# A change to a kernel

A Trainium2 kernel in raw Bass. Each change is traced through the code before it is run; then its result is given, and at the end why.

## The inputs

From the reference program:

~~~python
D_MODEL = 1024
BATCH = 1
SEQ = 256
DEPTH = 2
N_MIXERS = 2
N_META = 16
D_FF = 2816
CONV_WIDTH = 3
HEAD_DIM = 64
V_DIM = 2 * HEAD_DIM
N_HEADS = D_MODEL // (2 * HEAD_DIM)
ROT_DIM = HEAD_DIM // 4
ROPE_THETA = 500000.0
Q_BLOCK = 128
FRONT_PAD = Q_BLOCK - N_META
N_CONV_LAYERS = (DEPTH + N_MIXERS - 1) // N_MIXERS
N_ATTN_LAYERS = DEPTH // N_MIXERS
NORM_EPS = 1e-6
SUBLN_EPS = 1e-5
NEG_INF = -1e30
DEPTH_2 = 1
HEAD_DIM_2 = 128
DSA_HEADS = 4
MOBA_HEADS = 4
IDX_HEADS = 8
IDX_DIM = 64
DSA_TOPK_MAX = 256
MOBA_BLOCK = 256
MOBA_TOPK = 3
D_FF_2 = -(-8 * D_MODEL // 768) * 256
ROPE_THETA_2 = 10000.0
EPS = 1e-6
NEG = -1e30
DSA_Q_BLOCK = 128
MOBA_Q_BLOCK = 32
DSA_W = DSA_HEADS * HEAD_DIM_2
MOBA_W = MOBA_HEADS * HEAD_DIM_2
IN_SIZES = (DSA_W, DSA_W, DSA_W, IDX_HEADS * IDX_DIM, IDX_DIM, IDX_HEADS,
            MOBA_W, MOBA_W, MOBA_W, D_MODEL, D_MODEL)
IN_W = sum(IN_SIZES)
N_MOD = 6
_drawn_inputs = setup_inputs
def setup_inputs(seed=0):
    out = dict(first_inputs(seed))
    for name, value in second_inputs(seed + 1).items():
        if name != "x":
            out[name + "_2"] = value
    return out
def setup_inputs(seed=0):
    import zlib
    import numpy as np
    out = dict(_drawn_inputs(seed))
    spreads = {}
    factors = {'attn_subln_g': 4.648,
     'ln_ffn2': 3.121,
     'b_mod_2': 3.16,
     'g_mix_norm_2': 8.0,
     'g_ffn_norm_2': 6.875,
     'g_q_dsa_2': 8.0,
     'g_k_dsa_2': 8.0,
     'g_q_moba_2': 8.0,
     'g_k_moba_2': 8.0}
    for name, (base, spread) in spreads.items():
        noise = np.random.default_rng([zlib.crc32(name.encode()), seed]).standard_normal(out[name].shape)
        drawn = base * np.exp(spread * noise) if base else spread * noise
        out[name] = __import__('jax').numpy.asarray(drawn.astype(out[name].dtype))
    for name, factor in factors.items():
        out[name] = (out[name] * factor).astype(out[name].dtype)
    return out
~~~

## The kernel

This version passes the check below. Parts that the changes do not touch are left out, as marked.

~~~python
import math
from contextlib import ExitStack
import numpy as np
import concourse.bass as bass
from concourse import mybir
F32, F32R, BF16 = mybir.dt.float32, mybir.dt.float32r, mybir.dt.bfloat16
ACT = mybir.ActivationFunctionType
ALU = mybir.AluOpType
AX = mybir.AxisListType
P = 128
D = 1024
KT = D // P
SEQ, META = 256, 16
TOK = SEQ + META
FF = 2816
FT = FF // P
UNIT = 2048
RING = 4
# ... lines 19 to 41 left out
class Stage:
    def __init__(self, plan, name, units, tiles, tokens, k_outer, quad_banks=False, tail=False):
        self.name, self.units, self.tiles, self.T = name, units, tiles, tokens
# ... lines 45 to 57 left out
        for n in range(units):
            if k_outer:
# ... lines 60 to 64 left out
            if last:
                done += 8 if k_outer else GROUP
# ... lines 67 to 74 left out
def build(nc, w_units, mod_units, x_in, vectors, constants, tables2, out):
    ctx = ExitStack()
    with ctx:
# ... lines 78 to 82 left out
        stages = {}
        def stage(name, key, units, tiles, tokens, k_outer, quad=False):
            stages[key] = Stage(plan, name, units, tiles, tokens, k_outer, quad,
                                tail=k_outer and key not in ("br_dsa", "br_moba"))
        for layer in range(2):
            stage("gate_up", ("up", 2 * layer), 22, 44, TOK, False)
            stage("down", ("down", 2 * layer), 11, 8, TOK, True)
            if layer == 0:
# ... lines 91 to 93 left out
                stage("down", ("down", 1), 11, 8, TOK, True)
            else:
# ... lines 96 to 98 left out
                stage("down", ("down", 3), 11, 8, SEQ, True)
# ... lines 100 to 104 left out
        stage("down", ("down", 4), 11, 8, SEQ, True)
        n_units = plan["u"]
        assert n_units % RING == 0
        S0, I0, E0, A0, X0 = {}, {}, {}, {}, {}
        silus = given = events = a_tiles = x_tiles = 0
        for key, n_silu, n_event, n_tiles, x in (
                (("up", 0), 11, 11, FT, 8), ("conv_in", 0, 4, 8, 8), (("up", 1), 11, 11, FT, 8),
                (("up", 2), 11, 11, FT, 8), ("qkv", 0, 4, 8, 8), (("up", 3), 11, 11, FT, 8),
                ("w_in", 0, 2, 8, 8), ("br", 0, 4, 8, 0), (("up", 4), 11, 11, FT, 8)):
            S0[key], I0[key], E0[key], A0[key], X0[key] = silus, given, events, a_tiles, x_tiles
# ... lines 115 to 117 left out
        a_bytes = FT * TOK * 4
        mod_bytes = 8 * 256 * 4
        acc_bytes = MOD_PER * 256 * 4
        arena_at = -(-nc.sbuf_base // 32) * 32
        sb("arena", [P, (2 * a_bytes + mod_bytes + acc_bytes + 64) // 4])
        def at(name, offset, shape, dt=F32):
# ... lines 124 to 129 stand in the diff
        v1_T = at("v1_T", free1, [P, 4, TOK])
        qk1 = at("qk1", free1 + 4 * TOK * 4, [P, 2, 4, TOK])
        pT1 = at("pT1", free1 + 12 * TOK * 4, [P, 3, P])
        v1 = at("v1", free2, [P, 3, HEADS1, P])
        o1 = at("o1", 2 * a_bytes, [P, HEADS1, SEQ])
        KB = 1024
        qkv2 = {n: at(n, i * 4 * KB, [P, 4, SEQ]) for i, n in enumerate(("q_a", "k_a"))}
        v_a = at("v_a", 8 * KB, [P, 2, HEADS2, P])
        qkv2["q_b"] = at("q_b", 16 * KB, [P, 4, SEQ])
        qkv2["k_b"] = at("k_b", 20 * KB, [P, 4, SEQ])
        v_b = at("v_b", 24 * KB, [P, 2, HEADS2, P])
        v2_T = at("v2_T", 12 * KB, [P, 4, SEQ])
        qi = at("qi", 28 * KB, [P, 4, SEQ])
        gates = at("gates", 32 * KB, [P, 16, SEQ])
        work1 = at("work1", 48 * KB, [P, 4, SEQ])
        work2 = at("work2", 52 * KB, [P, 4, SEQ])
        tab = at("tab", 56 * KB, [P, 4, SEQ])
        o2_hi = at("o2_hi", 0, [P, 8, SEQ], F32R)
        o2_lo = at("o2_lo", 8 * KB, [P, 8, SEQ], F32R)
        z_hi = at("z_hi", 16 * KB, [P, 8, SEQ], F32R)
        z_lo = at("z_lo", 24 * KB, [P, 8, SEQ], F32R)
        raw = sb("raw_weights", [P, RING, UNIT])
# ... lines 152 to 159 stand in the diff
        norm_at = -(-nc.sbuf_base // 32) * 32
        sb("norm_area", [P, 5 * TOK])
        def norm_part(name, offset, shape, dt=F32):
            return nc.alloc_sbuf_tensor_at(name, shape, dt, offset=norm_at + offset)
# ... lines 164 to 177 left out
        silu_c = sb("silu_c", [P, KT])
# ... lines 179 to 190 left out
        ps = ctx.enter_context(nc.psum_tensor("ps", [P, 8, 512], F32))
        raw_loaded = [sem(f"raw_loaded{i}") for i in range(RING)]
# ... lines 193 to 195 left out
        S = {n: sem(n) for n in (
            "hi_ready", "lo_ready", "weights_used", "tile_done", "tile_evicted",
            "x_hi_ready", "x_ready", "act_in_ready", "a_hi_ready", "a_ready", "silu_done",
# ... lines 199 to 220 left out
        def _(sp):
            sp.dma_start(vec[:, :], vectors).then_inc(vectors_loaded, 16)
            sp.dma_start(h[:, :, :], x_in).then_inc(h_loaded, 16)
            for s in range(RING):
                sp.dma_start(raw[:, s, :], w_units[s]).then_inc(raw_loaded[s], 16)
            with sp.Fori(1, n_units // RING) as i:
                for s in range(RING):
                    sp.wait_ge(S["lo_ready"], RING * i + (s - RING + 1))
                    sp.dma_start(raw[:, s, :], w_units[RING * i + s]).then_inc(raw_loaded[s], 16)
            sp.wait_ge(out_stored, 16 * KT)
        @block.gpsimd
        def _(gp):
# ... lines 233 to 235 left out
            for u in range(MOD_UNITS):
                if u:
                    gp.wait_ge(S["mod_used"], u)
                if u == 3 * MOD_PER:
                    gp.wait_ge(S["a_ready"], A0["up", 3])
# ... lines 241 to 244 left out
        def _(pe):
            c = Count()
            def three_pass(dst, slot, col, hi, lo, start, stop):
                wh, wl = w_hi[:, slot, col:col + P], w_lo[:, slot, col:col + P]
                pe.matmul(dst, wh, hi, start=start, stop=False)
                pe.matmul(dst, wh, lo, start=False, stop=False)
                return pe.matmul(dst, wl, hi, start=False, stop=stop)
# ... lines 252 to 259 left out
            def group(st, g, xs, i=0, x_base=None, bank_busy=None, between=None):
                for half in range(2):
                    u = st.u0 + 2 * g + half + (1 if st.name == "w_in" else 0)
                    pe.wait_ge(S["lo_ready"], u + 1 + 4 * i)
                    for kk in range(4):
                        k = 4 * half + kk
                        if x_base is not None:
                            pe.wait_ge(S["x_ready"], x_base + k + 1)
                        for m in range(GROUP):
                            t = st.t0 + GROUP * g + m + (4 if st.name == "w_in" else 0)
                            if k == 0:
                                wait_bank(st, t, 8 * i)
                                if bank_busy is not None:
                                    bank_busy(m)
                            ins = three_pass(ps[:, st.bank(t), 0:st.T], u % RING, (kk * GROUP + m) * P,
                                             xs[0][:, k, 0:st.T], xs[1][:, k, 0:st.T], k == 0, k == KT - 1)
                            if k == KT - 1:
                                ins.then_inc(S["tile_done"], 1)
                        if between is not None:
                            for job in between.get(k, ()):
                                job()
                    if half == 0:
                        ins.then_inc(S["weights_used"], 1)
            def slab(st, xs, a_base, n, kk, tiles):
                u, k = st.u0 + n, 2 * n + kk
                pe.wait_ge(S["lo_ready"], u + 1)
                pe.wait_ge(S["a_ready"], a_base + k + 1)
                for m in tiles:
                    three_pass(ps[:, st.bank(st.t0 + m), 0:st.T], u % RING, (kk * 8 + m) * P,
                               xs[0][:, k, 0:st.T], xs[1][:, k, 0:st.T], k == 0, False)
            def k_outer(st, xs, a_base, done=(), done_units=0, busy=None):
                for n in range(st.units):
                    u = st.u0 + n
                    pe.wait_ge(S["lo_ready"], u + 1)
                    last = n == st.units - 1
                    order = [(kk, m) for kk in range(2) for m in range(8)]
                    if last:
                        order = [(kk, m) for m in range(8) for kk in range(2)]
                    if n < done_units:
                        order = [(kk, m) for kk, m in order if m not in done]
                    for kk, m in order:
                        k = 2 * n + kk
                        if m == 0:
                            pe.wait_ge(S["a_ready"], a_base + k + 1)
                        if k == 0:
                            wait_bank(st, st.t0 + m)
                            if busy is not None and m in busy:
                                busy[m]()
                        ins = three_pass(ps[:, st.bank(st.t0 + m), 0:st.T], u % RING, (kk * 8 + m) * P,
                                         xs[0][:, k, 0:st.T], xs[1][:, k, 0:st.T], k == 0, k == 2 * st.units - 1)
                        if k == 2 * st.units - 1:
                            ins.then_inc(S["tile_done"], 1)
                    if not last:
                        ins.then_inc(S["weights_used"], 1)
# ... lines 314 to 336 left out
            def mod_sums(part, bank):
                pe.wait_ge(S["mod_used"], MOD_PER * (part + 1))
# ... lines 339 to 342 left out
            def wait_side(part, m=None):
                if part is not None and m in (None, 2):
                    pe.wait_ge(S["mod_evicted"], part + 1)
                if m in (None, 3):
                    pe.wait_ge(S["rstd_kept"], c.now("rstd_kept"))
# ... lines 348 to 350 left out
            def group_0(st, x_base, part=None):
                between = {KT - 2: [lambda: column_sums(st.T, side_bank(st))]}
                if part is not None:
                    between[3] = [lambda: mod_sums(part, mod_bank(st))]
# ... lines 355 to 378 stand in the diff
            stats(TOK, side_bank(conv))
            first_groups(conv, X0["conv_in"], 0)
            with pe.Fori(0, 2) as i:
                group(conv, 2, (x_hi, x_lo), i)
                group(conv, 3, (x_hi, x_lo), i)
            k_outer(stages["conv_out"], (a_hi, a_lo), A0["conv_in"])
            stats(TOK, side_bank(stages["up", 1]))
            gate_up(1, X0["up", 1])
            k_outer(stages["down", 1], (a_hi, a_lo), A0["up", 1])
            stats(TOK, side_bank(stages["up", 2]))
            gate_up(2, X0["up", 2], 1)
            k_outer(stages["down", 2], (a_hi, a_lo), A0["up", 2])
# ... lines 391 to 428 left out
            def turn_p(s):
# ... lines 430 to 432 left out
                for w, at_key in enumerate((0, META, META + P)[:s % 2 + 2]):
                    ins = pe.transpose(ps[:, 6, w * P:(w + 1) * P], pair_b[:, 0, at_key:at_key + P], ident)
# ... lines 435 to 453 left out
            def head_spread(heads, banks):
                pe.wait_ge(S["head_columns"], c.now("head_sums"))
                for h, bank in zip(heads, (b for b in banks for _ in range(2))):
# ... lines 457 to 471 left out
            xs = (x_hi, x_lo)
# ... lines 473 to 475 left out
            group(qkv, 1, xs, between={
# ... lines 477 to 479 left out
            group(qkv, 2, xs, between={
# ... lines 481 to 486 left out
            group(qkv, 3, xs, between={
# ... lines 488 to 491 left out
            group(qkv, 4, xs, between={
# ... lines 493 to 498 left out
            group(qkv, 5, xs, between={
# ... lines 500 to 509 left out
            rot(3, 1, bank=5)
            values(11)
            rot(3, 3)
            pe.wait_ge(S["rotation_read"], 15)
# ... lines 514 to 520 stand in the diff
            for s in range(12, 16):
                if s < 15:
                    scores(s + 1)
                turn_p(s)
# ... lines 525 to 536 left out
            subln_spread(1, bank=6)
            pe.wait_ge(S["o_evicted"], 16)
            last_reads = {m: (lambda n: lambda: pe.wait_ge(S["act_in_ready"], I0["qkv"] + n))(n)
                          for m in range(8) for bank, n in ((7, 3), (6, 4)) if attn_out.bank(attn_out.t0 + m) == bank}
# ... lines 541 to 547 stand in the diff
            stats(SEQ, 7, evict=False)
            def small_group():
                u = w_in.u0
                pe.wait_ge(S["lo_ready"], u + 1)
                for k in range(KT):
                    pe.wait_ge(S["x_ready"], X0["w_in"] + k + 1)
# ... lines 554 to 561 stand in the diff
                for name, n in (("v_stored", c.now("turned")), ("rotation_read", c.now("rotated")),
                                ("head_std", c.now("head_sums")), ("normed_heads", c.now("head_spread") - 4),
                                ("o_evicted", c.now("pv_done"))):
                    if n:
# ... lines 566 to 582 left out
            def idx_scores(r):
                qt, heads = ((0, range(8)), (1, range(4)), (1, range(4, 8)))[r]
# ... lines 585 to 588 left out
                for b, i in enumerate(heads):
# ... lines 590 to 627 left out
            def turn_p2(s):
# ... lines 629 to 631 left out
                for comp in range(2):
                    for kt in range(n):
                        col = (comp * n + kt) * P
                        ins = pe.transpose(ps[:, 6, col:col + P], pair_b[:, comp, kt * P:(kt + 1) * P], ident)
# ... lines 636 to 646 left out
                                        pT2[:, comp * n + kt, :], start=kt == 0, stop=kt == n - 1)
                ins.then_inc(S["pv_done"], 1)
                c.up("pv_done")
            def qk_jobs(name):
# ... lines 651 to 656 stand in the diff
                3: [lambda: idx_scores(0)], 6: [lambda: idx_scores(1)]})
            group(w_in, 2, xs, between={
                0: [lambda: turn_v(0, 0)], 1: [lambda: turn_v(0, 1)], 2: [lambda: idx_scores(2)]})
            group(w_in, 3, xs, between=qk_jobs("q_a"))
            group(w_in, 4, xs, between=qk_jobs("k_a"))
            group(w_in, 5, xs, between={
# ... lines 663 to 666 left out
            group(w_in, 6, xs, between={
# ... lines 668 to 672 left out
            group(w_in, 7, xs, between=qk_jobs("k_b"))
            group(w_in, 8, xs, between={
# ... lines 675 to 678 left out
            group(w_in, 9, xs, between={1: [lambda: turn_p2(7)], 2: [lambda: values2(7)]})
            group(w_in, 10, xs)
            bank7_free()
            k_outer(stages["br_dsa"], (o2_hi, o2_lo), A0["w_in"])
            k_outer(stages["br_moba"], (o2_hi[:, 4:8, :], o2_lo[:, 4:8, :]), A0["w_in"] + 4)
# ... lines 684 to 690 stand in the diff
            nxt = [0]
            def chain(ins):
                ins.then_inc(S["vec_chain"], 1)
                dve.wait_ge(S["vec_chain"], c.up("vec_chain"))
            def low_part(u, i=0):
                dve.wait_ge(S["hi_ready"], u + 1 + 4 * i)
                dve.tensor_tensor(w_lo[:, u % RING, :], raw[:, u % RING, :], w_hi[:, u % RING, :].bitcast(F32),
                                  ALU.subtract).then_inc(S["lo_ready"], 1)
# ... lines 699 to 706 left out
            def low_half():
# ... lines 708 to 712 left out
                ins = dve.tensor_tensor(w_lo[:, u % RING, cols], raw[:, u % RING, cols],
                                        w_hi[:, u % RING, cols].bitcast(F32), ALU.subtract)
# ... lines 715 to 719 left out
            def gated_eviction(n, g, i=0):
# ... lines 721 to 723 left out
                gate, up = pair_a[:, :, 0:T], pair_b[:, :, 0:T]
                if A0["up", n] + g > 0:
                    dve.wait_ge(S["a_ready"], A0["up", n] + 2 * g + 4 * i)
                dve.wait_ge(S["tile_done"], t + 2 + 8 * i)
                if n < 4:
                    dve.tensor_tensor(gate, ps[:, b:b + 2, 0:T], bcast(rstd, T), ALU.mult).then_inc(S["tile_evicted"], 2)
# ... lines 730 to 732 left out
                if n < 4:
                    dve.tensor_tensor(up, ps[:, b + 2:b + 4, 0:T], bcast(rstd, T), ALU.mult).then_inc(S["tile_evicted"], 2)
                else:
                    dve.tensor_copy(up, ps[:, b + 2:b + 4, 0:T]).then_inc(S["tile_evicted"], 2)
                dve.wait_ge(S["tile_evicted"], st.evicted(t + 4) + 8 * i)
                dve.wait_ge(S["silu_done"], S0["up", n] + g + 1 + 2 * i)
# ... lines 739 to 745 stand in the diff
                    split_to(st.u0 + 2 * g + 5)
                    gated_eviction(n, g)
                split_to(st.u0 + 9)
                with dve.Fori(0, 4) as i:
# ... lines 750 to 758 left out
            def mod_part(part):
                for n in range(MOD_PER):
                    dve.wait_ge(mod_loaded, 16 * (MOD_PER * part + n + 1))
                    if part == 0 and n == 0:
                        dve.wait_ge(S["silu_c_ready"], 1)
                    elif n == 0:
                        dve.wait_ge(S["mod_psum"], part)
                    acc = mod_acc[:, n, :]
                    chain(dve.tensor_scalar(acc, mod_w[:, 0, :], silu_c[:, 0:1], None, ALU.mult))
                    for j in range(1, 8):
                        ins = dve.scalar_tensor_tensor(acc, mod_w[:, j, :], silu_c[:, j:j + 1], acc, ALU.mult, ALU.add)
# ... lines 770 to 773 left out
            def mod_evict(part, bank):
                cols = slice(2 * MOD_PER * part, 2 * MOD_PER * (part + 1))
                dve.wait_ge(S["mod_psum"], part + 1)
                dve.tensor_tensor(mod[:, cols], ps[:, bank, 288:288 + 2 * MOD_PER],
                                  vec[:, V_BMOD + 2 * MOD_PER * part:V_BMOD + 2 * MOD_PER * (part + 1)],
                                  ALU.add).then_inc(S["mod_evicted"], 1)
            def down(n, mod_work=iter(())):
                st = stages["down", n]
# ... lines 782 to 797 left out
            def root(T, between=None):
# ... lines 799 to 801 left out
                if between is not None:
                    between()
                dve.wait_ge(S["rstd_spread"], c.up("rstd_spread"))
            def tail(st, gain, nx, next_gain, shift=None, normed=True, part=None):
                T = st.T
                off = TOK - T
                split_to(nx.u0 + 1)
                if normed:
# ... lines 810 to 813 left out
                    root(T, between=lambda: low_half())
                update_and_prepare(T, off, gain, next_gain, shift, normed, nx, spread=ps[:, side_bank(nx), :], part=part,
                                   src=None if normed else st)
            def second_gains(part):
                mod_evict(part, 6)
# ... lines 819 to 823 left out
                for w in range(2):
                    chain(dve.tensor_tensor(gain2[:, 8 * w:8 * w + 8], gain2[:, 8 * w:8 * w + 8],
                                            vec[:, V_GMIX + 8 * w:V_GMIX + 8 * w + 8], ALU.mult))
            def update_and_prepare(T, off, gain, next_gain, shift, normed, nx, update=True, spread=None, part=None, src=None, between=None):
# ... lines 828 to 833 stand in the diff
                            if m >= 2:
                                dve.wait_ge(S["h_ready"], n_h + m - 1)
                            dve.tensor_tensor(pair_a[:, m % 2, 0:T], f[:, m, 0:T], spread[:, 0:T], ALU.mult)\
                               .then_inc(S["vec_chain"], 1)
                            c.up("vec_chain")
                    k = m - 1
                    if update and 0 <= k < 8:
# ... lines 841 to 846 left out
                        dve.scalar_tensor_tensor(h[:, k, off:off + T], scaled, gain[:, k:k + 1], h[:, k, off:off + T],
                                                 ALU.mult, ALU.add).then_inc(S["h_ready"], 1)
                    k = m - 2
# ... lines 850 to 857 stand in the diff
                        between[m]()
                if update:
                    c.up("h_ready", 8)
# ... lines 861 to 865 left out
                if part is not None:
                    second_gains(part)
                else:
                    low_half()
                root(T, between=low_half)
                for m in range(8 + 2):
                    if m < 8:
                        dve.tensor_tensor(f[:, m, 0:T], h[:, m, off:off + T], spread[:, 0:T], ALU.mult)\
# ... lines 874 to 876 left out
                    if 0 <= k < 8:
                        dve.wait_ge(S["vec_chain"], c.now("vec_chain") - (1 if m < 8 else 0))
                        dve.tensor_scalar(f[:, k, 0:T], f[:, k, 0:T], next_gain[:, k:k + 1], shift[:, k:k + 1],
                                          ALU.mult, ALU.add).then_inc(S["full_ready"], 1)
# ... lines 881 to 887 stand in the diff
                if deferred:
                    root(nx.T, between=lambda: split_to(nx.u0 + 5))
                    dve.tensor_copy(rstd[:, 0:nx.T], ps[:, side_bank(nx), 0:nx.T]).then_inc(S["rstd_kept"], 1)
                    if part is not None:
                        mod_evict(part, 6 if nx.quad else nx.bank(nx.t0 + 6))
# ... lines 893 to 902 left out
            for n in range(4):
                dve.tensor_scalar(g_out[:, 8 * n:8 * n + 8], ln(n // 2, 1 + 4 * (n % 2)), 0.5, None, ALU.mult)
            dve.tensor_scalar(g_out[:, 48:49], vec[:, V_SUB:V_SUB + 1], 1.0 - LAMBDA_INIT, None, ALU.mult)
            dve.tensor_tensor(lam[:, 0:2], vec[:, V_LAM:V_LAM + 4:2], vec[:, V_LAM + 1:V_LAM + 4:2], ALU.mult)
            dve.wait_ge(h_loaded, 16)
            update_and_prepare(TOK, 0, None, ln(0, 0), None, False, stages["up", 0], update=False,
                               between={5: lambda: split_to(1)})
# ... lines 910 to 916 left out
            chain(dve.tensor_tensor(lam[:, 4:5], lam[:, 2:3], lam[:, 3:4], ALU.subtract))
# ... lines 918 to 920 left out
            down(0, mod_part(0))
            conv = stages["conv_in"]
            tail(stages["down", 0], g_out[:, 0:8], conv, ln(0, 2))
            before_evictions(conv, part=0)
            for g in range(6):
# ... lines 926 to 928 left out
                if g < 4:
                    for q, dst in enumerate((pair_a, pair_b)):
                        dve.wait_ge(S["tile_done"], t + 2 + 2 * q)
                        dve.tensor_tensor(dst[:, :, :], ps[:, b + 2 * q:b + 2 * q + 2, 0:TOK], bcast(rstd, TOK),
                                          ALU.mult).then_inc(S["tile_evicted"], 2)
                    dve.wait_ge(S["tile_evicted"], conv.evicted(t + 4))
                    chain(dve.tensor_tensor(pair_a[:, :, :], pair_a[:, :, :], pair_b[:, :, :], ALU.mult))
                    taps = [V_CONV + 8 * j + 2 * g for j in range(3)]
                    for back in range(3):
                        for m in range(2):
                            y, w = f[:, 2 * g + m, back:TOK], vec[:, taps[2 - back] + m:taps[2 - back] + m + 1]
                            if back == 0:
                                ins = dve.tensor_scalar(y, pair_a[:, m, :], w, None, ALU.mult)
                            else:
                                ins = dve.scalar_tensor_tensor(y, pair_a[:, m, 0:TOK - back], w, y, ALU.mult, ALU.add)
# ... lines 944 to 948 left out
                else:
                    for q, dst in enumerate((pair_a, pair_b)):
# ... lines 951 to 953 left out
                        if g == 5:
                            dve.wait_ge(S["a_ready"], A0["conv_in"] + 2 * q + 2)
                        dve.tensor_tensor(dst[:, :, :], ps[:, b + 2 * q:b + 2 * q + 2, 0:TOK], bcast(rstd, TOK),
                                          ALU.mult).then_inc(S["tile_evicted"], 2)
                        dve.wait_ge(S["tile_evicted"], conv.evicted(t + 2 + 2 * q))
                        dve.tensor_tensor(dst[:, :, :], dst[:, :, :], f[:, k:k + 2, :], ALU.mult)\
                           .then_inc(S["act_in_ready"], 1)
                    for q, src in enumerate((pair_a, pair_b)):
                        k = 4 * (g - 4) + 2 * q
                        dve.wait_ge(S["a_hi_ready"], E0["conv_in"] + 2 * (g - 4) + q + 1)
                        dve.tensor_tensor(a_lo[:, k:k + 2, :], src[:, :, :], a_hi[:, k:k + 2, :].bitcast(F32),
                                          ALU.subtract).then_inc(S["a_ready"], 2)
# ... lines 966 to 968 left out
            down(1, mod_part(1))
            up2 = stages["up", 2]
            tail(stages["down", 1], g_out[:, 8:16], up2, ln(1, 0))
            before_evictions(up2, part=1)
            gate_up(2)
            down(2, mod_part(2))
            qkv = stages["qkv"]
            tail(stages["down", 2], g_out[:, 16:24], qkv, ln(1, 2))
            before_evictions(qkv, part=2)
            def evict4(st, g, dst, T, scaled):
                t = st.t0 + GROUP * g + (4 if st.name == "w_in" else 0)
                for m in (0, 2):
                    dve.wait_ge(S["tile_done"], t + m + 2)
                    if scaled:
                        ins = dve.tensor_tensor(dst[:, m:m + 2, :], ps[:, m:m + 2, 0:T], bcast(rstd, T), ALU.mult)
# ... lines 984 to 987 left out
            def maxima(n, scale):
# ... lines 989 to 993 left out
                dve.tensor_scalar(col[:, 2:4], col[:, 0:2], -scale, None, ALU.mult).then_inc(S["max_ready"], 1)
# ... lines 995 to 1003 left out
            def combine(s):
                n = META + P * (s % 2 + 1)
                col = factors()
                chain(dve.tensor_scalar(pair_a[:, 1, 0:n], pair_a[:, 1, 0:n], col[:, 7:8], lam[:, 5:6], ALU.mult, ALU.mult))
                if s:
                    dve.wait_ge(S["p_turned"], s)
                dve.scalar_tensor_tensor(pair_b[:, 0, 0:n], pair_a[:, 0, 0:n], col[:, 6:7], pair_a[:, 1, 0:n],
                                         ALU.mult, ALU.subtract).then_inc(S["weights_ready"], 1)
                c.up("p_turned")
            def rope(g, m, bank=7):
                x, turned = qk1[:, g % 2, m, :], f[:, 4 + m, :]
                dve.wait_ge(S["rotated"], c.up("rotated"))
                dve.tensor_tensor(turned, ps[:, bank, 0:TOK], sin1, ALU.mult).then_inc(S["rotation_read"], 1)
                dve.tensor_tensor(x, x, cos1, ALU.mult).then_inc(S["vec_chain"], 1)
# ... lines 1018 to 1023 left out
            def subln(r, bank=7):
                x = o1[:, 2 * r:2 * r + 2, :].rearrange("p a n -> p (a n)")
                dve.wait_ge(S["head_spread"], c.up("head_spread"))
                dve.scalar_tensor_tensor(x, x, g_out[:, 48:49], ps[:, bank, :], ALU.mult, ALU.mult)\
                   .then_inc(S["act_in_ready"], 1)
# ... lines 1029 to 1035 stand in the diff
            evict_qk(0)
            low_half()
            rope(0, 0)
            low_half()
# ... lines 1040 to 1122 left out
            down(3, mod_part(3))
            w_in = stages["w_in"]
            tail(stages["down", 3], g_out[:, 24:32], w_in, gain2[:, 0:8], shift=mod[:, 0:8], part=3)
            def rotation(dst, which, x, r=None):
# ... lines 1127 to 1134 left out
                ins = dve.tensor_tensor(dst, swapped, sin, ALU.mult)
                if r is None:
                    for qt in range(2):
                        ins = dve.tensor_scalar(wi[:, qt, :], ps[:, 7, SEQ + qt * P:SEQ + qt * P + 8], IDX_SCALE,
                                                None, ALU.mult)
                ins.then_inc(S["rotation_read"], 1)
                dve.tensor_tensor(x, x, cos, ALU.mult).then_inc(S["vec_chain"], 1)
# ... lines 1142 to 1145 left out
            def idx_add(r):
                qt, heads = ((0, range(8)), (1, range(4)), (1, range(4, 8)))[r]
# ... lines 1148 to 1150 left out
                for b, i in enumerate(heads):
                    before = mask[:, META + P - P * qt:META + P - P * qt + n] if i == 0 else score[:, qt, 0:n]
                    at_col = 512 * (i % 2) + b // 2 * n
                    ins = dve.scalar_tensor_tensor(score[:, qt, 0:n], src[:, at_col:at_col + n], wi[:, qt, i:i + 1], before,
                                                   ALU.mult, ALU.add)
                    if i < heads[-1]:
# ... lines 1157 to 1164 left out
            def select(qt):
                n = P * (qt + 1)
                x = score[:, qt, 0:n]
                chain(dve.tensor_scalar(x, x, TAKEN / 2, NEG, ALU.is_gt, ALU.mult))
                dve.tensor_tensor(sel[:, qt, 0:n], x, mask[:, META + P - P * qt:META + P - P * qt + n],
                                  ALU.add).then_inc(S["sel_ready"], 1)
            def qk_norm(n, name, r):
                x = qkv2[name][:, 2 * r:2 * r + 2, :].rearrange("p a n -> p (a n)")
                dve.wait_ge(S["head_spread"], c.up("head_spread"))
                dve.scalar_tensor_tensor(x, x, vec[:, V_GQK + n:V_GQK + n + 1], ps[:, 7, :], ALU.mult, ALU.mult)\
# ... lines 1175 to 1178 left out
            def normalise(s):
# ... lines 1180 to 1182 left out
                for comp in range(2):
                    ins = dve.tensor_scalar(pair_b[:, comp, 0:n], pair_a[:, comp, 0:n], col[:, 6 + comp:7 + comp],
                                            None, ALU.mult)
# ... lines 1186 to 1283 left out
            for which in range(2):
                heads = slice(4 * which, 4 * which + 4)
                dve.wait_ge(S["a_hi_ready"], E0["w_in"] + which + 1)
                dve.tensor_tensor(o2_lo[:, heads, :], f[:, heads, 0:SEQ], o2_hi[:, heads, :].bitcast(F32),
                                  ALU.subtract).then_inc(S["a_ready"], 4)
# ... lines 1289 to 1292 left out
            for m in range(0, 8, 2):
                t = dsa.t0 + m
                dve.wait_ge(S["tile_done"], t + 2)
                dve.tensor_tensor(gates[:, m:m + 2, :], ps[:, t % 8:t % 8 + 2, 0:SEQ], gates[:, m:m + 2, :],
                                  ALU.mult).then_inc(S["tile_evicted"], 2)
            split_to(end_of(moba) + 2)
            for n in range(4 + 2):
                if n < 4:
# ... lines 1301 to 1303 left out
                    dve.tensor_tensor(gates[:, 8 + m:10 + m, :], ps[:, t % 8:t % 8 + 2, 0:SEQ], gates[:, 8 + m:10 + m, :],
                                      ALU.mult).then_inc(S["tile_evicted"], 2)
# ... lines 1306 to 1310 left out
                if n >= 2:
                    m = 2 * (n - 2)
                    dve.wait_ge(S["a_hi_ready"], E0["br"] + n - 2 + 1)
                    dve.tensor_tensor(z_lo[:, m:m + 2, :], gates[:, m:m + 2, :], z_hi[:, m:m + 2, :].bitcast(F32),
                                      ALU.subtract).then_inc(S["a_ready"], 2)
# ... lines 1316 to 1318 left out
            down(4)
            last = stages["down", 4]
            for m in range(8):
                dve.wait_ge(S["tile_done"], last.t0 + m + 1)
                dve.scalar_tensor_tensor(h[:, m, META:TOK], ps[:, last.bank(last.t0 + m), 0:SEQ], mod[:, 40 + m:41 + m],
                                         h[:, m, META:TOK], ALU.mult, ALU.add).then_inc(S["h_ready"], 1)
        @block.scalar
        def _(act):
            c = Count()
            nxt = [0]
            def high_part(u, i=0):
                act.wait_ge(raw_loaded[u % RING], 16 * (u // RING + 1) + 16 * i)
                if u >= RING:
                    name, n = used_by[u - RING]
                    act.wait_ge(S[name], n + (8 if name == "tile_done" else 2) * i)
                act.activation(w_hi[:, u % RING, :], raw[:, u % RING, :], ACT.Copy).then_inc(S["hi_ready"], 1)
# ... lines 1335 to 1337 left out
                    nxt[0] += 1
            def gated(n, g, i=0):
                st = stages["up", n]
                T, t = st.T, st.t0 + GROUP * g
# ... lines 1342 to 1348 stand in the diff
                for g in range(2):
                    split_to(st.u0 + 2 * g + 5)
                    gated(n, g)
                split_to(st.u0 + 9)
# ... lines 1353 to 1371 left out
            def tail(st, nx, next_gain, full=False, normed=True, bank=None):
                T = st.T
                off = TOK - T
                split_to(nx.u0 + 2)
                act.activation(eps[:, 2:3], eps[:, 0:1], ACT.Sqrt)
                if normed:
                    for m in range(8):
# ... lines 1379 to 1381 left out
                        act.activation(f[:, m, 0:T], sums, ACT.Copy).then_inc(S["f_ready"], 1)
# ... lines 1383 to 1385 left out
                prepare(T, off, next_gain, full, bank)
            def prepare(T, off, next_gain, full, bank, update=True, split_after=None):
                for m in range(8):
# ... lines 1389 to 1395 stand in the diff
                        split_to(1)
                c.up("sq_used", 6)
                if full:
# ... lines 1399 to 1405 stand in the diff
            def ln(layer, which):
                at_col = V_LN + 8 * (6 * layer + which)
                return vec[:, at_col:at_col + 8]
# ... lines 1409 to 1420 left out
            tail(stages["down", 0], conv, ln(0, 2), bank=side_bank(conv))
            before_evictions(conv, side_bank(conv))
            for g in range(6):
                split_to(conv.u0 + 2 * g + 5)
                if g >= 4:
                    for q, src in enumerate((pair_a, pair_b)):
                        k = 4 * (g - 4) + 2 * q
                        act.wait_ge(S["act_in_ready"], I0["conv_in"] + 2 * (g - 4) + q + 1)
                        act.activation(a_hi[:, k:k + 2, :], src[:, :, :], ACT.Copy).then_inc(S["a_hi_ready"], 1)
# ... lines 1430 to 1433 left out
            tail(stages["down", 1], up2, ln(1, 0), bank=side_bank(up2))
            before_evictions(up2, side_bank(up2))
            gate_up(2)
            tail(stages["down", 2], qkv, ln(1, 2), bank=7)
# ... lines 1438 to 1450 left out
            def store_p(s):
                w = s % 2 + 2
                act.wait_ge(S["p_turned"], c.up("p_turned"))
                act.activation(pT1[:, 0:w, :], ps[:, 6, 0:w * P].rearrange("p (w n) -> p w n", w=w), ACT.Copy)\
                   .then_inc(S["pT_ready"], 1)
            def store_o(s):
                head, cols = s // 2, slice(P * (s % 2), P * (s % 2) + P)
                act.wait_ge(S["pv_done"], s + 1)
                act.activation(o1[:, head, cols], ps[:, 6, 3 * P:4 * P], ACT.Copy).then_inc(S["o_evicted"], 1)
# ... lines 1460 to 1462 left out
            def store_v(n):
                g, w = n // 3, n % 3
                act.wait_ge(S["turned"], n + 1)
                act.activation(v1[:, w, 4 * g:4 * g + 4, :], ps[:, 7, :].rearrange("p (a n) -> p a n", a=4),
                               ACT.Copy).then_inc(S["v_stored"], 1)
# ... lines 1468 to 1470 left out
                    act.wait_ge(S["head_columns"], 1)
                act.activation(head_col[:, 0:8], ps[:, 7, 0:8], ACT.Sqrt,
                               bias=eps[:, 1:2], scale=1.0 / P).then_inc(S["head_std"], 1)
# ... lines 1474 to 1480 stand in the diff
            split()
            split()
            exps(0)
# ... lines 1484 to 1547 left out
            tail(stages["down", 3], w_in, None, full=True, bank=7)
            def qk_squares(group, name):
                act.wait_ge(S["tile_evicted"], w_in.evicted(w_in.t0 + GROUP * (group + 2)))
# ... lines 1551 to 1562 left out
            def store_v2(n):
                act.wait_ge(S["turned"], 6 + n + 1)
                act.activation((v_a, v_b)[n // 2][:, n % 2, :, :], ps[:, 7, :].rearrange("p (a n) -> p a n", a=4),
                               ACT.Copy).then_inc(S["v_stored"], 1)
            def exps2(s):
                soften(P * (s % 2 + 1), P ** -0.5)
            def store_p2(s):
                w = 2 * (s % 2 + 1)
                act.wait_ge(S["p_turned"], c.up("p_turned"))
                act.activation(pT2[:, 0:w, :], ps[:, 6, 0:w * P].rearrange("p (w n) -> p w n", w=w), ACT.Copy)\
                   .then_inc(S["pT_ready"], 1)
            def store_o2(s):
# ... lines 1575 to 1577 left out
                act.activation(f[:, head:head + 2, cols], ps[:, 7, 0:2 * P].rearrange("p (a n) -> p a n", a=2), ACT.Copy)\
                   .then_inc(S["o_evicted"], 1)
            def branch_hi(which):
                heads = slice(4 * which, 4 * which + 4)
                act.wait_ge(S["o_evicted"], 16 + 4 * which + 4)
                act.activation(o2_hi[:, heads, :], f[:, heads, 0:SEQ], ACT.Copy).then_inc(S["a_hi_ready"], 1)
# ... lines 1584 to 1593 left out
            for n, (group, name) in enumerate(((2, "q_a"), (3, "k_a"))):
                split()
                qk_squares(group, name)
# ... lines 1597 to 1649 left out
            for m in range(0, 8, 2):
                act.wait_ge(S["act_in_ready"], I0["br"] + m // 2 + 1)
                act.activation(z_hi[:, m:m + 2, :], gates[:, m:m + 2, :], ACT.Copy).then_inc(S["a_hi_ready"], 1)
# ... lines 1653 to 1658 left out
            for m in range(KT):
                act.wait_ge(S["h_ready"], n_h + m + 1)
                act.dma_start(out[:, m, :], h[:, m, META:TOK]).then_inc(out_stored, 16)
def _constants():
# ... lines 1663 to 1676 left out
    def table(tokens, dim, theta, block):
# ... lines 1678 to 1681 left out
        for b in range(0, P, block):
            for part in range(2):
                cos[b + part * half:b + (part + 1) * half] = np.cos(ang)
                sin[b + part * half:b + (part + 1) * half] = np.sin(ang)
# ... lines 1686 to 1690 left out
def _layout(a):
# ... lines 1692 to 1696 left out
    def k_outer(w):
        return w.reshape(-1, 2, P, D).transpose(0, 2, 1, 3).reshape(-1, P, UNIT)
    def gate_up(w):
        return grouped(pairs(w, [s for g in range(FT // 2) for s in (256 * g, FF + 256 * g)]))
    units = []
    for i in range(2):
        units += [gate_up(a["ffn1_w_gu"][i]), k_outer(a["ffn1_w_down"][i])]
        if i == 0:
            w = a["conv_w_in"][0]
            units += [grouped(np.concatenate([pairs(w, [s for g in range(4) for s in (D + 256 * g, 2 * D + 256 * g)]),
                                              w[:, 0:D]], axis=1)),
                      k_outer(a["conv_w_out"][0])]
        else:
            w = a["attn_w_qkv"][0]
            v = 2 * D
            units += [grouped(pairs(w, [0, D, v, v + 256, 256, D + 256, 512, D + 512, v + 512, v + 768, 768, D + 768])),
                      k_outer(a["attn_w_o"][0])]
        units += [gate_up(a["ffn2_w_gu"][i]), k_outer(a["ffn2_w_down"][i])]
# ... lines 1715 to 1717 left out
    units.append(small.reshape(KT, P, 256).transpose(1, 0, 2).reshape(1, P, UNIT))
    starts = (1536, 1024, 0, 512, 3144, 2120, 2632, 3656, 4168, 4680, 5192)
    units.append(grouped(np.concatenate([w[:, s:s + 512] for s in starts], axis=1)))
    units += [k_outer(a["w_br_dsa_2"][0]), k_outer(a["w_br_moba_2"][0]), k_outer(a["w_out_2"][0]),
              gate_up(a["w_gate_up_2"][0]), k_outer(a["w_down_2"][0])]
    mod_units = a["w_mod_2"][0].reshape(P, 8, MOD_UNITS, 256).transpose(2, 0, 1, 3)
    x = np.concatenate([a["meta_tokens"], a["x"][0]], axis=0).reshape(TOK, KT, P).transpose(2, 1, 0)
# ... lines 1725 to 1736 left out
def kernel(**inputs):
# ... lines 1738 to 1745 left out
    out = nc.dram_tensor("out", (P, KT, SEQ), F32, kind="ExternalOutput").ap()
# ... lines 1747 to 1750 left out
~~~

## The check

Each version is built for the chip and then run in the instruction-level simulator with its race detector on. The run must end, and the outputs must be finite and agree with the reference within bounds. A version can fail by a data race, a semaphore race, a deadlock, NaN or inf, wrong values, a read of memory that it has not written, or a refusal by the build. The simulator fills memory that was never written with NaN and refuses most reads of bytes that still belong to an earlier tile. The race detector takes semaphore waits and drains, with what follows from them, as order. Queue order serves between TensorE's matmuls and transposes, except in the row-tile case below; on another engine it does not order a compute instruction's write after an earlier compute instruction's read, whatever the distance. It also counts as data races, when nothing orders them, two engines on one PSUM bank and 32-partition quadrant, reads included; two matmuls from different row tiles of one tiling mode into one bank and quadrant; and two Pool instructions in which different Q7 cores both read or both write the same 16 partitions, the cores being counted from each operand's start partition. A wait on an engine's compute instruction covers its earlier compute instructions. Most reads of SBUF or PSUM bytes last written under another tensor's name are refused, padding included.

## Change 1, to the kernel above

~~~diff
--- before.py
+++ after.py
@@ -124,6 +124,9 @@
             return nc.alloc_sbuf_tensor_at(name, shape, dt, offset=arena_at + offset)
         a_hi = at("a_hi", 0, [P, FT, TOK], F32R)
         a_lo = at("a_lo", a_bytes, [P, FT, TOK], F32R)
+        a_hi_s = at("a_hi_s", 0, [P, FT, SEQ], F32R)
+        a_lo_s = at("a_lo_s", FT * SEQ * 4, [P, FT, SEQ], F32R)
+        a_of = {TOK: (a_hi, a_lo), SEQ: (a_hi_s, a_lo_s)}
         mod_w = at("mod_w", 2 * a_bytes, [P, 8, 256])
         mod_acc = at("mod_acc", 2 * a_bytes + mod_bytes, [P, MOD_PER, 256])
         free1, free2 = 8 * TOK * 4, a_bytes + 8 * TOK * 4
@@ -152,8 +155,12 @@
         w_hi = sb("w_hi", [P, RING, UNIT], F32R)
         w_lo = sb("w_lo", [P, RING, UNIT], F32R)
         h = sb("h", [P, KT, TOK])
+        x_at = -(-nc.sbuf_base // 32) * 32
         x_hi = sb("x_hi", [P, KT, TOK], F32R)
         x_lo = sb("x_lo", [P, KT, TOK], F32R)
+        x_hi_s = nc.alloc_sbuf_tensor_at("x_hi_s", [P, KT, SEQ], F32R, offset=x_at)
+        x_lo_s = nc.alloc_sbuf_tensor_at("x_lo_s", [P, KT, SEQ], F32R, offset=x_at + KT * SEQ * 4)
+        x_of = {TOK: (x_hi, x_lo), SEQ: (x_hi_s, x_lo_s)}
         f = sb("f", [P, KT, TOK])
         pair_a = sb("pair_a", [P, 2, TOK])
         pair_b = sb("pair_b", [P, 2, TOK])
@@ -355,24 +362,24 @@
                 if st.u0 == 0:
                     between[5] = [lambda: lambda_sums()]
                     between[6] = [lambda: pe.wait_ge(S["lam_exp"], 1)] + between[6]
-                group(st, 0, (x_hi, x_lo), x_base=x_base, between=between)
+                group(st, 0, x_of[st.T], x_base=x_base, between=between)
             def first_groups(st, x_base, part=None):
                 bank = side_bank(st)
                 group_0(st, x_base, part)
                 spread(st.T, bank)
                 c.up("rstd_kept")
-                group(st, 1, (x_hi, x_lo), bank_busy=lambda m: wait_side(part, m))
+                group(st, 1, x_of[st.T], bank_busy=lambda m: wait_side(part, m))
             def gate_up(n, x_base, part=None, deferred=True):
                 st = stages["up", n]
                 if deferred:
                     first_groups(st, x_base, part)
                 else:
-                    group(st, 0, (x_hi, x_lo), x_base=x_base)
-                    group(st, 1, (x_hi, x_lo), bank_busy=lambda m: wait_side(part, m))
+                    group(st, 0, x_of[st.T], x_base=x_base)
+                    group(st, 1, x_of[st.T], bank_busy=lambda m: wait_side(part, m))
                 with pe.Fori(0, 4) as i:
-                    group(st, 2, (x_hi, x_lo), i)
-                    group(st, 3, (x_hi, x_lo), i)
-                group(st, 10, (x_hi, x_lo))
+                    group(st, 2, x_of[st.T], i)
+                    group(st, 3, x_of[st.T], i)
+                group(st, 10, x_of[st.T])
             gate_up(0, 0)
             k_outer(stages["down", 0], (a_hi, a_lo), A0["up", 0])
             conv = stages["conv_in"]
@@ -514,7 +521,7 @@
             scores(12)
             attn_out = stages["attn_out"]
             early = [m for m in range(8) if attn_out.bank(attn_out.t0 + m) < 4]
-            a_in = (a_hi, a_lo)
+            a_in = a_of[SEQ]
             def early_slab(k):
                 slab(attn_out, a_in, A0["qkv"], k // 2, k % 2, early)
             pe.wait_ge(S["tile_evicted"], attn_out.evicted(attn_out.t0))
@@ -541,7 +548,7 @@
             k_outer(attn_out, a_in, A0["qkv"], done=early, done_units=2, busy=last_reads)
             stats(SEQ, side_bank(stages["up", 3]))
             gate_up(3, X0["up", 3])
-            k_outer(stages["down", 3], (a_hi, a_lo), A0["up", 3])
+            k_outer(stages["down", 3], a_of[SEQ], A0["up", 3])
             w_in = stages["w_in"]
             stats(SEQ, 7)
             mod_sums(3, 6)
@@ -554,8 +561,8 @@
                     for m in range(2):
                         if k == 0:
                             wait_bank(w_in, w_in.t0 + m)
-                        ins = three_pass(ps[:, m, 0:SEQ], u % RING, (k * 2 + m) * P, x_hi[:, k, 0:SEQ],
-                                         x_lo[:, k, 0:SEQ], k == 0, k == KT - 1)
+                        ins = three_pass(ps[:, m, 0:SEQ], u % RING, (k * 2 + m) * P, x_hi_s[:, k, :],
+                                         x_lo_s[:, k, :], k == 0, k == KT - 1)
                         if k == KT - 1:
                             ins.then_inc(S["tile_done"], 2)
             def bank7_free():
@@ -651,6 +658,7 @@
                 return {0: [lambda: qk_sums()], 2: [lambda: qk_spread(0)], 3: [lambda: qk_spread(1)],
                         4: [lambda: qk_rotate(name, 0)], 5: [lambda: qk_rotate(name, 1)]}
             small_group()
+            xs = x_of[SEQ]
             group(w_in, 0, xs, between={1: [lambda: key_and_weights()]})
             group(w_in, 1, xs, between={
                 0: [lambda: rotate_qi(0)], 1: [lambda: rotate_qi(1)],
@@ -684,7 +692,7 @@
             k_outer(stages["w_out"], (z_hi, z_lo), A0["br"])
             stats(SEQ, side_bank(stages["up", 4]), evict=False)
             gate_up(4, X0["up", 4], deferred=False)
-            k_outer(stages["down", 4], (a_hi, a_lo), A0["up", 4])
+            k_outer(stages["down", 4], a_of[SEQ], A0["up", 4])
         @block.vector
         def _(dve):
             c = Count()
@@ -739,7 +747,8 @@
                 dve.tensor_tensor(up, gate, up, ALU.mult).then_inc(S["act_in_ready"], 1)
                 dve.wait_ge(S["a_hi_ready"], e + 1 + 2 * i)
                 k = bass.ds(2 * g + 4 * i, 2)
-                dve.tensor_tensor(a_lo[:, k, 0:T], up, a_hi[:, k, 0:T].bitcast(F32), ALU.subtract).then_inc(S["a_ready"], 2)
+                hi, lo = a_of[T]
+                dve.tensor_tensor(lo[:, k, 0:T], up, hi[:, k, 0:T].bitcast(F32), ALU.subtract).then_inc(S["a_ready"], 2)
             def gate_up(n):
                 st = stages["up", n]
                 for g in range(2):
@@ -828,6 +837,7 @@
                 n_h = c.now("h_ready")
                 n_v = c.now("vec_chain")
                 deferred = shift is None
+                hi, lo = x_of[T]
                 for m in range(8 + 2):
                     if update and m < 8:
                         if normed:
@@ -850,8 +860,8 @@
                     if k >= 0 and nx is not None:
                         if deferred:
                             dve.wait_ge(S["x_hi_ready"], c.up("x_hi_ready"))
-                            dve.scalar_tensor_tensor(x_lo[:, k, 0:T], h[:, k, off:off + T], next_gain[:, k:k + 1],
-                                                     x_hi[:, k, 0:T].bitcast(F32), ALU.mult, ALU.subtract)\
+                            dve.scalar_tensor_tensor(lo[:, k, 0:T], h[:, k, off:off + T], next_gain[:, k:k + 1],
+                                                     hi[:, k, 0:T].bitcast(F32), ALU.mult, ALU.subtract)\
                                .then_inc(S["x_ready"], 1)
                         add_square(k, T)
                     if between is not None and m in between:
@@ -881,7 +891,7 @@
                     k = m - 2
                     if k >= 0:
                         dve.wait_ge(S["x_hi_ready"], c.up("x_hi_ready"))
-                        dve.tensor_tensor(x_lo[:, k, 0:T], f[:, k, 0:T], x_hi[:, k, 0:T].bitcast(F32),
+                        dve.tensor_tensor(lo[:, k, 0:T], f[:, k, 0:T], hi[:, k, 0:T].bitcast(F32),
                                           ALU.subtract).then_inc(S["x_ready"], 1)
             def before_evictions(nx, deferred=True, part=None):
                 split_to(nx.u0 + 4)
@@ -1029,7 +1039,7 @@
             def subln_lo(r):
                 heads = slice(2 * r, 2 * r + 2)
                 dve.wait_ge(S["a_hi_ready"], E0["qkv"] + r + 1)
-                dve.tensor_tensor(a_lo[:, heads, 0:SEQ], o1[:, heads, :], a_hi[:, heads, 0:SEQ].bitcast(F32),
+                dve.tensor_tensor(a_lo_s[:, heads, :], o1[:, heads, :], a_hi_s[:, heads, :].bitcast(F32),
                                   ALU.subtract).then_inc(S["a_ready"], 2)
             def evict_qk(g):
                 evict4(qkv, QK_GROUP[g], qk1[:, g % 2, :, :], TOK, True)
@@ -1342,7 +1352,7 @@
                 act.wait_ge(S["tile_evicted"], st.evicted(t + 2) + 8 * i)
                 act.activation(pair_a[:, :, 0:T], pair_a[:, :, 0:T], ACT.Silu).then_inc(S["silu_done"], 1)
                 act.wait_ge(S["act_in_ready"], I0["up", n] + g + 1 + 2 * i)
-                act.activation(a_hi[:, bass.ds(2 * g + 4 * i, 2), 0:T], pair_b[:, :, 0:T], ACT.Copy)\
+                act.activation(a_of[T][0][:, bass.ds(2 * g + 4 * i, 2), 0:T], pair_b[:, :, 0:T], ACT.Copy)\
                    .then_inc(S["a_hi_ready"], 1)
             def gate_up(n):
                 st = stages["up", n]
@@ -1389,7 +1399,7 @@
                     if update:
                         act.wait_ge(S["h_ready"], c.up("h_ready"))
                     if not full:
-                        act.activation(x_hi[:, m, 0:T], h[:, m, off:off + T], ACT.Identity,
+                        act.activation(x_of[T][0][:, m, 0:T], h[:, m, off:off + T], ACT.Identity,
                                        scale=next_gain[:, m:m + 1]).then_inc(S["x_hi_ready"], 1)
                     square(m, h[:, m, off:off + T], T)
                     if m == split_after:
@@ -1399,7 +1409,7 @@
                     root(T, bank)
                     for m in range(8):
                         act.wait_ge(S["full_ready"], c.up("full_ready"))
-                        act.activation(x_hi[:, m, 0:T], f[:, m, 0:T], ACT.Copy).then_inc(S["x_hi_ready"], 1)
+                        act.activation(x_of[T][0][:, m, 0:T], f[:, m, 0:T], ACT.Copy).then_inc(S["x_hi_ready"], 1)
             def before_evictions(nx, bank):
                 split_to(nx.u0 + 5)
                 root(nx.T, bank)
@@ -1474,7 +1484,7 @@
             def subln_hi(r):
                 heads = slice(2 * r, 2 * r + 2)
                 act.wait_ge(S["act_in_ready"], I0["qkv"] + r + 1)
-                act.activation(a_hi[:, heads, 0:SEQ], o1[:, heads, :], ACT.Copy).then_inc(S["a_hi_ready"], 1)
+                act.activation(a_hi_s[:, heads, :], o1[:, heads, :], ACT.Copy).then_inc(S["a_hi_ready"], 1)
             def split():
                 split_to(nxt[0] + 1)
             split()
~~~

### Trace

1. The hunks in order.
- Arena: adds `a_hi_s` at 0 and `a_lo_s` at `FT * SEQ * 4`, both [P, 22, 256], and `a_of`.
- x area: adds `x_hi_s` at `x_at`, `x_lo_s` at `x_at + KT*SEQ*4`, and `x_of`.
- PE `group_0`, `first_groups`, `gate_up`: operands become `x_of[st.T]`.
- PE attention output: `a_in = a_of[SEQ]`. `down` 3 and `down` 4 read `a_of[SEQ]`.
- PE `small_group` reads `x_hi_s`, `x_lo_s`. `xs = x_of[SEQ]` is set before the w_in groups.
- DVE: the gated `a_lo` write, the two `x_lo` writes and `subln_lo` take the new names.
- ACT: the gated `a_hi` write, the two `x_hi` writes and `subln_hi` take the new names.
No semaphore, wait or PSUM bank changes.

2. Byte map of the arena, with TOK = 272. `a_bytes` = 22*272*4 = 23936. Old `a_hi` is [0, 23936) and old `a_lo` is [23936, 47872). New `a_hi_s` is [0, 22528) and `a_lo_s` is [22528, 45056). Both lie inside the arena, so space does not grow. The offsets 22528 and 8192 are multiples of 4, so the element alignment in the Trainium skill's SBUF page holds.

3. x area. `x_hi` takes 8*272*4 = 8704 bytes, a multiple of 32, so `x_lo` starts at `x_at + 8704` and ends at `x_at + 17408`. `x_hi_s` is [0, 8192) and `x_lo_s` is [8192, 16384) relative to `x_at`. `x_lo_s` head 0 covers the last 512 bytes of `x_hi`, so the switch from TOK to SEQ must fall after all TOK reads. The last TOK readers are the qkv groups 0 to 5. The first SEQ writer is `prepare` for `up` 3, which waits `h_ready`; that follows the attn_out tiles, and PE issues those after the qkv groups. The `tile_done` waits behind the h update cover the earlier matmuls. The switch is ordered.

4. Names of x by stage. `up` 0, conv_in, `up` 1, `up` 2 and qkv have T = TOK. `up` 3 has T = SEQ: its `down` stage is declared with SEQ, and `stats(SEQ, side_bank(stages["up", 3]))` stands before it. Writers use `x_of[T]` with T of the finished stage. For qkv the finished stage is `down` 2, T = TOK, and the reader is `xs = (x_hi, x_lo)`. For `up` 3 the finished stage is attn_out; its declaration is left out, but its `a_in` readers and `stats(SEQ, ...)` show SEQ. For w_in the finished stage is `down` 3, SEQ; `small_group` and the later `xs` read the `_s` names. For `up` 4 `stats(SEQ, ...)` is printed. Names match.

5. Is the rebinding of `xs` a hazard for earlier code? `group` takes `xs` as a parameter and runs at build time. The qkv groups have already been emitted. `small_group` names its tensors itself. Nothing printed closes over `xs` afterwards.

6. a buffers in the gated stages. `up` 0, 1, 2 write under `a_of[272]` and `down` 0, 1, 2 read `(a_hi, a_lo)`. `up` 3 and `up` 4 write under `a_of[256]` and `down` 3, 4 read `a_of[SEQ]`. In the loop `k = bass.ds(2*g + 4*i, 2)`: g = 2, i = 0 gives 4; g = 3, i = 3 gives 18; group 10 gives 20, ending at 22 = FT. In range.

7. Neighbours of the `_s` tensors in `up` 4. `z_hi` is [16384, 24576) and `z_lo` is [24576, 32768). `up` 4 writes them over only after `tile_done` of w_out has led to the h update, so PE has finished with z. `gates` at [32768, 49152) overlaps `a_lo_s` beyond 32768; its last readers on ACT and DVE precede w_out's `a_ready`. This closes on the printed waits.

8. Attention stage, where the arena holds other tensors beside a. `free1` = 8704, `free2` = 23936 + 8704 = 32640. `v1_T` is [8704, 13056). `qk1` is [13056, 21760). `pT1` starts at `free1 + 12*TOK*4` = 8704 + 13056 = 21760, size 3*128*4 = 1536, so [21760, 23296). `v1` is [32640, 44928). The old head slots used were `a_hi` [0, 8704) and `a_lo` [23936, 32640), both within the gaps.

9. New head slots. `a_hi_s` heads 0 to 7: [0, 8192), free of the others. `a_lo_s` heads 0 to 7: [22528, 30720). Does it meet `pT1`? Head 0 is [22528, 23552), and `pT1` reaches 23296. They share [22528, 23296), 768 bytes per partition. `v1` begins at 32640 and is clear.

10. Who writes these bytes, and when? ACT `store_p(s)` does `act.activation(pT1[:, 0:w, :], ...)` with `w = s % 2 + 2`. For s = 12 and 14, w = 2: [21760, 22784), touching head 0 in [22528, 22784). For s = 13 and 15, w = 3: [21760, 23296), touching all 768 bytes. DVE `subln_lo(0)` writes `a_lo_s[:, 0:2, :]`, [22528, 24576).

11. When does `subln_lo(0)` run against the last `store_p`? PE has `early_slab(k)` for the attn_out tiles in banks below 4, defined and given its bank wait (`attn_out.evicted(attn_out.t0)`) before the loop over s = 12..15, and `k_outer(..., done=early, done_units=2)` skips those tiles for units 0 and 1, k = 0..3. The early calls themselves stand in left-out lines; their placement before the final steps points to heads 0..3 being finished while s = 12..15 still run. `slab` waits `a_ready` at `a_base + k + 1`, so `subln_lo(0)` precedes k = 0's slab.

12. Follow head 0. With `subln_lo(0)` done before the tail of the loop, `store_p(13)` and `store_p(15)` write the 768 bytes under `pT1`. Afterwards `k_outer` on attn_out runs n = 0, kk = 0, k = 0 for the tiles not in `early`, and the third-operand matmul `pe.matmul(dst, wh, lo, ...)` reads `xs[1][:, 0, 0:256]` = `a_lo_s` head 0. Those bytes were last written as `pT1`. The check refuses that read. Were the store to come first and `subln_lo(0)` between it and its PV matmuls, `values` would read `pT1` bytes last written as `a_lo_s`, the same kind of failure.

13. Is there also a race? `subln_lo(0)` waits only `a_hi_ready` from ACT, which covers earlier ACT stores, but PE reads of `pT1` only as far as ACT had waited for them, for instance in a left-out `store_o` that stands before. A later `store_p` is ordered after DVE's write when its `combine` follows `subln_lo(0)` on DVE. The positions are in left-out lines, so a race is possible but not shown. Values would be wrong as well had the refusal not come first.

14. Forecast. The overlap of `a_lo_s` head 0 with `pT1` is certain in bytes, and the later read of head 0 by the remaining attn_out tiles meets bytes held by the other name. An unordered pair may be reported before it, depending on unseen placement. The refused read of another tensor's data ranks first, the data race second.

Verdict before the run: it reads memory that it has not written, or goes out of bounds (chance of passing: 4 in 100).

### Result

The version failed with a data race.

~~~text
RaceCondition: Single-core race (core 0)
WRITE(a_lo_s_52) without proper synchronization with prior op READ(pT1_57) which is PE instruction #6363, but this WRITE is only synchronized with PE instructions through #6361.
Prior Instruction I-5291 :  PE Matmult out=[dt.float32@ps_set+3456:[[4096, 128], [1, 128]]] in=[dt.float32@pT1_57_set+128:[[384, 128], [1, 128]], dt.float32@v1_58_set+1792:[[3072, 128], [1, 128]]] start_tensor_calc=False stop_tensor_calc=True tile_size=(128, 128) tile_position=(0, 0)  update:S[pv_done]++1
Current Instruction I-11581 : DVE TensorTensor out=[dt.float32r@a_lo_s_52_set:[[5632, 128], [1, 512]]] in=[dt.float32@o1_59_set:[[2048, 128], [1, 512]], dt.float32@a_hi_s_51_set:[[5632, 128], [1, 512]]] op=AluOpType.subtract  update:S[a_ready]+=2
~~~

## Trying a fix

Step 9 found the overlap and step 13 the possible race: I-11581 is `subln_lo(0)` writing `a_lo_s` from byte 22528. PE #6363 reads `pT1` [22272, 22784), but the DVE is ordered only through #6361. The repair needs disjoint bytes: offset `a_bytes`, past `pT1`'s end at 23296.

~~~diff
--- before.py
+++ after.py
@@ -126,5 +126,5 @@
         a_lo = at("a_lo", a_bytes, [P, FT, TOK], F32R)
         a_hi_s = at("a_hi_s", 0, [P, FT, SEQ], F32R)
-        a_lo_s = at("a_lo_s", FT * SEQ * 4, [P, FT, SEQ], F32R)
+        a_lo_s = at("a_lo_s", a_bytes, [P, FT, SEQ], F32R)
         a_of = {TOK: (a_hi, a_lo), SEQ: (a_hi_s, a_lo_s)}
         mod_w = at("mod_w", 2 * a_bytes, [P, 8, 256])
~~~

Heads 0 to 7 of `a_lo_s` become [23936, 32128), between `pT1`, which ends at 23296, and `v1`, which starts at 32640. The whole tensor ends at 46464, below `mod_w` at 47872, so no space is added. No count or wait changes. The first message may have hidden a fault in the x names or in a left-out user of the old ones; the printed order speaks against it, so a pass is likely. Chance of passing: 88 in 100.

The patched version passed the check.

The run confirms that disjoint bytes end the race and that it hid no second fault outside this overlap that the check reports; the patched version was not run on a chip. The patch cures the fault and adds no order. It gives up only the direct packing of `a_lo_s` behind `a_hi_s`: 1408 bytes lie between them. On the printed map, the 2944 bytes between `v1`'s end at 44928 and `o1` at 47872 could have held `pT1` instead; that was not run, and left-out lines could place something there.

## Why change 1 failed

A write needs a synchronised order after another engine's earlier read of the same bytes; the check's rules and the message both say so. Before the change placement protected these lines: `a_lo` began at 23936, above the end of `pT1`, so no wait was needed. A chip would be exposed as well (not run): the overview page of the Trainium skill calls unsynchronised concurrent access to the same memory a real hazard.

The trace in hindsight. Steps 9 and 10 found the right bytes and both owners. The forecast went wrong in steps 12 and 14, and in the last sentence of step 13, which takes the refusal as given. Step 12 took an order from left-out lines ("With `subln_lo(0)` done before the tail of the loop") and built a refused read from it. The message shows only that the write is ordered after PE #6361, two instructions before the last value matmul of s = 12, and not after that matmul; it does not place the write against `store_p(13)` or `store_p(15)`. The second case of step 12 has the pair of the message, the write and a value matmul, but expects a refused read where the check reports a race. Step 14 ranked the refused read first, although only the byte overlap was certain and the timing was not.

Step 13 asked the deciding question: what orders `subln_lo(0)` after the PE reads of `pT1`. It found only the wait on `a_hi_ready`, which serves `o1` and `a_hi_s`, while the PE readers of `pT1` signal `pv_done`. It left open that a left-out `store_o` might supply the order; the message shows that nothing does. The unguarded write stopped the run before any later read by `k_outer` could be judged. Whether that read would have been refused was not shown. In the patched version the ranges are disjoint, so neither can arise.

To carry over. When a tensor in a hand-placed arena is packed tighter, map it against every tensor that uses the same bytes. Tensors whose data are needed at the same time must have disjoint bytes. Where one follows the other, its writes must be ordered, for example by a wait or an explicit drain, after the other's reads and writes; check this before predicting what a later read would see.
